# A change to a kernel

A Trainium2 kernel in raw Bass. Each change is traced through the code before it is run; then its result is given, and at the end why.

## The inputs

From the reference program:

~~~python
D_MODEL = 1024
BATCH = 1
SEQ = 512
DEPTH = 1
CHUNK = 64
D_CONV = 1024
CONV_WIDTH = 3
HEAD_DIM = 64
N_HEADS = 16
D_ATT = N_HEADS * HEAD_DIM
Q_BLOCK = 128
N_GROUPS = 4
EXPERTS_PER_GROUP = 8
N_EXPERTS = N_GROUPS * EXPERTS_PER_GROUP
TOP_K = 2
D_EXPERT = 512
MOE_BLOCK = 256
EPS = 1e-6
SPLITS = (D_CONV, D_CONV, D_CONV, D_ATT, D_ATT, D_ATT, N_HEADS, D_MODEL, D_MODEL)
D_IN_PROJ = sum(SPLITS)
DEPTH_2 = 2
RMS_EPS = 1e-6
M_HEADS = 4
M_HEAD_DIM = D_MODEL // 4
M_WIDTH = M_HEADS * M_HEAD_DIM
CONV_K = 4
P_GROUPS = 4
P_WINDOWS = (2, 4, 8, 16)
P_GROUP_DIM = D_MODEL // 4
P_WIDTH = P_GROUPS * P_GROUP_DIM
A_IN = 3 * M_WIDTH + 2 * M_HEADS + 2 * P_WIDTH
A_OUT_IN = M_WIDTH + P_WIDTH
C_HEADS = 8
QK_NOPE = 128
QK_ROPE = 64
QK_HEAD = QK_NOPE + QK_ROPE
V_HEAD = 128
Q_LORA = 384
KV_LORA = 256
C_WIDTH = C_HEADS * V_HEAD
C_IN = Q_LORA + KV_LORA + QK_ROPE + C_WIDTH
ROPE_THETA = 10000.0
N_A = (DEPTH_2 + 1) // 2
N_C = DEPTH_2 // 2
_drawn_inputs = setup_inputs
def setup_inputs(seed=0):
    out = dict(first_inputs(seed))
    for name, value in second_inputs(seed + 1).items():
        if name != "x":
            out[name + "_2"] = value
    return out
def setup_inputs(seed=0):
    import zlib
    import numpy as np
    out = dict(_drawn_inputs(seed))
    spreads = {}
    factors = {'conv_b': 3.604,
     'a_norm_g_2': 2.745,
     'a_conv_b_2': 4.515,
     'a_head_norm_g_2': 7.774,
     'a_skip_2': 8.0,
     'c_norm_g_2': 8.0,
     'c_q_norm_g_2': 8.0,
     'c_kv_norm_g_2': 8.0,
     'c_qn_g_2': 8.0,
     'c_kn_g_2': 8.0}
    for name, (base, spread) in spreads.items():
        noise = np.random.default_rng([zlib.crc32(name.encode()), seed]).standard_normal(out[name].shape)
        drawn = base * np.exp(spread * noise) if base else spread * noise
        out[name] = __import__('jax').numpy.asarray(drawn.astype(out[name].dtype))
    for name, factor in factors.items():
        out[name] = (out[name] * factor).astype(out[name].dtype)
    return out
~~~

## The kernel

This version passes the check below. Parts that the changes do not touch are left out, as marked.

~~~python
from contextlib import ExitStack
import numpy as np
import concourse.bass as bass
from concourse import mybir
F32 = mybir.dt.float32
F32R = mybir.dt.float32r
BF16 = mybir.dt.bfloat16
I32 = mybir.dt.int32
ALU = mybir.AluOpType
ACT = mybir.ActivationFunctionType
AX_X = mybir.AxisListType.X
P = 128
SEQ = 512
D = 1024
TT = SEQ // P
KC = D // P
EPS = 1e-6
MASKED = -1e30
H1, HD1 = 16, 64
NG, EPG = 4, 8
NE = NG * EPG
FE = 512
FC = FE // P
CAP = 64
SPLIT_KC = KC - 1
TOPK = 2
OVF = SEQ * TOPK // CAP - 1
NBLK = NE + OVF + 1
MH, MD = 4, 256
NPOOL = 4
CH, NOPE, ROPE, VH = 8, 128, 64, 128
LAG = 3
AHEAD = 2
PIECES = 4
QKH = NOPE + ROPE
# ... lines 36 to 42 stand in the diff
SLICE = 8192
RINGS = 3
BIG = 16384
A0 = BASE + 2 * RINGS * SLICE
V2_PAD = 128
MISC = A0 + 8 * BIG + V2_PAD
C_ID, C_UP, C_ONE, C_CAUSAL, C_CAUSALT, C_BLOCK, C_IOTA, C_INVF, C_RCNT, C_BACK, C_ROW, C_SPARE, C_END = (
    0, 128, 256, 384, 512, 640, 768, 832, 864, 928, 936, 944, 945)
VECS = ["norm_mix_g", "conv_w0", "conv_w1", "conv_w2", "conv_b", "norm_ffn_g", "a_norm_g", "a_conv_w0",
        "a_conv_w1", "a_conv_w2", "a_conv_w3", "a_conv_b", "a_head_norm_g", "a_skip", "a_pool_scale", "c_norm_g"]
V_QN = len(VECS) * KC
V_KVN = V_QN + QL // P
V_QG = V_KVN + KVL // P
V_KG = V_QG + 1
V_BF = V_KG + 1
V_BI = V_BF + 1
V_BG = V_BI + 1
V_END = V_BG + 1
TWO_PI = (6.28125, 0.0019350051879882812, 3.0199159819e-07)
ROUNDER = 12582912.0
def constants():
    c = np.zeros((P, C_END), np.float32)
    r = np.arange(P)
    c[:, C_ID:C_UP] = np.eye(P)
    c[:, C_UP:C_ONE] = r[:, None] < r[None, :]
    c[:, C_ONE:C_CAUSAL] = 1.0
    c[:, C_CAUSAL:C_CAUSALT] = np.where(r[None, :] > r[:, None], MASKED, 0.0)
    c[:, C_CAUSALT:C_BLOCK] = np.where(r[:, None] > r[None, :], MASKED, 0.0)
    c[:, C_BLOCK:C_IOTA] = np.where(r[None, :] // 64 > r[:, None] // 64, MASKED, 0.0)
    c[:, C_IOTA:C_INVF] = np.arange(CAP)
    c[:, C_BACK:C_ROW] = np.arange(EPG) - 64
    rows = np.arange(TOPK)[:, None] * SEQ + np.arange(TT)[None, :] * P
    c[:, C_ROW:C_SPARE] = rows.reshape(-1)[None, :] + r[:, None] + 1
    c[:, C_SPARE] = TOPK * SEQ + r + 1
    c[:, C_INVF:C_RCNT] = np.float32(10000.0) ** (-np.arange(0, ROPE, 2, dtype=np.float32) / np.float32(ROPE))
    for g in range(NPOOL):
        c[:, C_RCNT + 16 * g:C_RCNT + 16 * g + 16] = 1.0 / np.minimum(np.arange(16) + 1, 2 ** (g + 1))
    return c
def groups_of(key):
    return [(key, g) for g in range(2 * KC if key[0] == "v1" else KC)]
def slice_of(key):
    return {"q1": ("qk", key[1]), "k1": ("qk", key[1]), "v1": ("v1", key[1]), "gatt": ("gatt", key[1] // 2)}[key[0]]
def head_steps():
    n, steps, before = H1 * TT, [], ("qk", 0)
    after = {("qk", j): ("qk", j + 1) if j == 6 else ("gatt", j // 2) if j % 2 else ("v1", (j + 1) // 2) for j in range(1, 7)}
    after |= {("v1", s): ("qk", 2 * s + 1) for s in range(4)} | {("gatt", s): ("qk", 2 * s + 2) for s in range(3)}
    after |= {("qk", 6): ("v1", 3), ("v1", 3): ("qk", 7), ("qk", 7): ("gatt", 3), ("gatt", 3): ("att_out", 0)}
    for w in range(KC):
        beside = [("q1", w + 1), ("k1", w + 1)] if w < KC - 1 else []
        if w % 2 and w < KC - 1:
            beside += [("v1", (w + 1) // 2, tp) for tp in range(2)]
        elif w < KC - 2:
            beside += [("gatt", w), ("gatt", w + 1)]
        else:
            beside += [("gatt", w)]
        items = [8 * w + e for e in range(8)]
        if w == 0:
            items = [None] * AHEAD + items
        elif w == KC - 1:
            items = items + [None] * LAG
        groups = [g for key in beside for g in groups_of(key)]
        weight = [1 if key[0] == "v1" else 2 for key, _ in groups]
        place = [(sum(weight[:k + 1]) * len(items) - 1) // sum(weight) for k in range(len(groups))]
        for e, item in enumerate(items):
            here = [g for g, p in zip(groups, place) if p == e]
            done = [key for key, g in here if g == len(groups_of(key)) - 1]
            begun = []
            for key, _ in here:
                if slice_of(key) != before:
                    before = slice_of(key)
                    begun.append(before)
            steps.append([item, here, done, begun])
    steps.append([None, [], [], []])
    plan, pieces = [], []
    for t, (i, here, done, begun) in enumerate(steps):
        for b in begun:
            pieces += [(after[b], q) for q in range(PIECES)]
        now, pieces = pieces[:3], pieces[3:]
        k = t - AHEAD - LAG
        plan.append((i, here, done, now, k if 0 <= k < n else None, k - 1 if 0 <= k - 1 < n else None))
    assert not pieces
    return plan
def outputs_in_order():
# ... lines 126 to 158 left out
    for i in range(n + LAG + 1):
        o += ([("knT", 3, a) for a in range(2)] + [("kpT", 3)]) * (i == LAST_KEYS)
        o += [("PT3", i - LAG)] * (0 <= i - LAG < n) + [("O3", i - LAG - 1)] * (0 <= i - LAG - 1 < n) + [("S3", i)] * (i < n)
    o += [("OT3", j) for j in range(KC)] + [("out3", n, t) for n in range(2) for t in range(TT)]
    return {k: n for n, k in enumerate(o)}
def banks_of(order):
    beside = {key for _, _, done, _, _, _ in head_steps() for key in done}
    used, place, turn, dense = [0] * 8, {}, 0, 0
    for key in order:
        if key[0] == "S1":
            b = key[1] % 3
        elif key[0] == "PT1":
            b = 3 + key[1] % 2
        elif key[0] == "O1":
            b = 5
        elif key[0] == "mix_out":
            b = 4 * key[1] + key[2]
        elif key[0] in ("h2T", "x4T"):
            b = key[2]
        elif key[0] == "w_out2":
            b = 4 * key[1] + key[2]
        elif key[0] == "cin":
            b = 4 * (1 - key[1]) + key[2]
        elif key[0] == "z3":
            b = 4 + key[2]
        elif key[0] == "cT":
            b = key[1] % 4
        elif key[0] == "logits":
            b = 4
        elif key in beside:
# ... lines 189 to 196 left out
def build_kernel(nc, t):
    with ExitStack() as ctx:
# ... lines 199 to 654 left out
        def _(pool):
# ... lines 656 to 759 left out
            for h in range(CH):
# ... lines 761 to 763 left out
                elif h == 1:
# ... lines 765 to 774 left out
        def _(act):
# ... lines 776 to 805 left out
            def take_root(n):
                vars_[0] += 1
                act.wait_ge(var_made, vars_[0])
                nc.scalar.activation(root[:, 0:n], var[:, 0:n], ACT.Sqrt).then_inc(root_made, 1)
# ... lines 810 to 817 left out
            take_root(TT)
# ... lines 819 to 823 left out
            copy(up_b[:, :], const[:, C_UP:C_ONE]).then_inc(const_made, 1)
            copy(ones_b[:, :], const[:, C_ONE:C_CAUSAL]).then_inc(const_made, 1)
            for j in range(KC):
                evict_hi(("hT", 0, j), hT_hi[0][:, j, :], vcol("norm_mix_g", j))
            split(1, slices1)
            for jj in range(4):
                n = slice_no[("cc", jj)]
                for a in range(2):
                    j = 2 * jj + a
                    src = until_made(act, ("cc", j))
                    if j >= 2:
                        act.wait_ge(z_made, j - 1)
                    took(copy(cc_t[j % 2][:, :], src[:, :]), ("cc", j))
                for k in range(3):
                    split(n + 2 + k, slices1)
            for s in range(4):
                for j in (2 * s, 2 * s + 1):
                    src = until_made(act, ("gconv", j))
                    took(nc.scalar.activation(mixT[:, j, :], src[:, :], ACT.Sigmoid), ("gconv", j))
                split(slice_no[("gconv", s)] + 2, slices1)
            until_made(act, ("forget", 0))
            split(slice_no[("forget", 0)] + 2, slices1)
            for s in range(4):
                until_made(act, ("conv_out", 2 * s + 1))
                split(slice_no[("conv_out", s)] + 2, slices1)
                if s == 0:
                    act.wait_ge(sem("f_abs_made"), 1)
                    step(nc.scalar.activation(f_e[:, :], f_abs[:, :], ACT.Exp, scale=-1.0))
                    nc.scalar.activation(f_l[:, :], f_e[:, :], ACT.Ln, bias=1.0).then_inc(sem("f_log_made"), 1)
            def split_piece(n, q):
                if q == 0:
                    act.wait_ge(w_landed[n % RINGS], landings(n))
                copy(piece_view(w_hi, n, q), piece_view(raw, n, q)).then_inc(w_hi_made, 1)
            def v1_out(s, tp):
                src = until_made(act, ("v1", s, tp))
                took(copy(v1[:, 2 * tp:2 * tp + 2, 256 * s:256 * s + 256],
                          src[:, :].rearrange("p (t n) -> p t n", t=2)), ("v1", s, tp))
            def q1_high(j):
                src = until_made(act, ("q1", j))
                for x in range(2):
                    ins = copy(q_both[j % 2][x][half_rows(x), :], src[half_rows(x), :], HD1 ** -0.5)
                ins.then_inc(sem("qk_hi"), 1)
            def k1_high(j):
                src = until_made(act, ("k1", j))
                for x in range(2):
                    copy(k_high[j % 2][x][half_rows(1 - x), :], src[half_rows(x), :])
                    ins = copy(k_high[j % 2][x][half_rows(x), :], src[half_rows(x), :])
                ins.then_inc(sem("qk_hi"), 1)
            for tp in range(2):
                v1_out(0, tp)
            split(slice_no[("v1", 0)] + 2, slices1)
            q1_high(0)
            k1_high(0)
            for i, _, done, now, pt, _ in plan:
                for key, q in now:
                    split_piece(slice_no[key], q)
                if i is not None:
                    keys = (i % TT + 1) * P
                    act.wait_ge(sem("max1_made"), i + 1)
                    if i >= 4:
                        act.wait_ge(results, order[("PT1", i - 4)] + 1)
                    if i >= 8:
                        until_taken(act, ("O1", i - 8))
                    took(nc.scalar.activation(p_t[i % 4][:, 0:keys], bank_of(("S1", i))[:, 0:keys], ACT.Exp,
                                              bias=neg_max[:, i % 8:i % 8 + 1], accum_out=row_sum[:, i % 8:i % 8 + 1]), ("S1", i))
                for key in done:
                    if key[0] == "v1":
                        v1_out(*key[1:])
                    elif key[0] == "q1":
                        q1_high(key[1])
                    elif key[0] == "k1":
                        k1_high(key[1])
                    else:
                        src = until_made(act, key)
                        took(copy(gattT[:, key[1], :], src[:, :]), key)
                if pt is not None and pt % 2 == 0:
                    keys = (pt % TT + 1) * P
                    src = until_made(act, ("PT1", pt))
                    if pt >= 2:
                        act.wait_ge(results, order[("O1", pt - 2)] + 1)
# ... lines 904 to 918 stand in the diff
                            act.wait_ge(results, order[(PT, i - 4)] + 1)
                        if i >= 8:
                            until_taken(act, (O, i - 8))
# ... lines 922 to 928 stand in the diff
                until_taken(act, ("gatt", j))
                nc.scalar.activation(gattT[:, j, :], gattT[:, j, :], ACT.Sigmoid).then_inc(sem("gatt_made"), 1)
            for s in range(4):
                until_made(act, ("att_out", 2 * s + 1))
                split(slice_no[("att_out", s)] + 2, slices1)
            def mix_squares(n, tt):
                until_taken(act, ("mix_out", n, tt))
                squares(x1_tok[:, tt, 512 * n:512 * n + 512], sq_junk[:, :], tt * 2 + n)
            def h2T_out(h, tt):
                src = until_made(act, ("h2T", h, tt))
                took(copy(h2T[:, tt, 4 * h:4 * h + 4, :], src[:, :].rearrange("p (c n) -> p c n", c=4)), ("h2T", h, tt))
            split_wide("mix_out", 0, KC, slices1)
            for tt in range(TT):
                mix_squares(0, tt)
            step(nc.scalar.activation(mark[:, 3:4], const[:, C_ONE:C_ONE + 1], ACT.Sqrt))
            for tt in range(TT):
                h2T_out(0, tt)
            for tt in range(TT):
                mix_squares(1, tt)
                if tt >= 1:
                    h2T_out(1, tt - 1)
            take_root(TT)
            act.wait_ge(sem("h2_rstd"), 1)
            for tt in range(TT):
                copy(h2g[:, tt, :], h2g[:, tt, :], rstd[:, tt:tt + 1]).then_inc(sem("h2_rows"), 1)
            act.wait_ge(sem("router_e1"), 1)
            nc.scalar.activation(eg[:, :, :], cand_g[:, :, :], ACT.Exp).then_inc(sem("router_e2"), 1)
            act.wait_ge(sem("router_e3"), 1)
            nc.scalar.activation(sm[:, 6, 0:4], sm[:, 5, 0:4], ACT.Exp).then_inc(sem("router_e4"), 1)
            def gate_high(e, p, half):
                if half == 0:
                    act.wait_ge(gate_done, each(e, 1))
                    act.wait_ge(gate_landed[p], each((e[0], e[1] - p), 8, 16))
                cs = slice(half * KC // 2, min(half * KC // 2 + KC // 2, SPLIT_KC))
                copy(gate_hi[:, cs, :], ring_gate[p][:, cs, :]).then_inc(gate_hi_made, 1)
            def up_high(e, p):
                act.wait_ge(up_done, each(e, 1))
                act.wait_ge(up_landed[p], each((e[0], e[1] - p), 8, 16))
                for half in range(2):
                    cs = slice(half * KC // 2, min(half * KC // 2 + KC // 2, SPLIT_KC))
                    copy(up_hi[:, cs, :], ring_up[p][:, cs, :]).then_inc(up_hi_made, 1)
            def down_high(e, p):
                act.wait_ge(down_done, each(e, 1))
                act.wait_ge(down_landed[p], each((e[0], e[1] - p), 8, 16))
                for half in range(2):
                    cs = slice(half * FC // 2, (half + 1) * FC // 2)
                    copy(down_hi[:, cs, :], ring_down[p][:, cs, :]).then_inc(down_hi_made, 1)
            def x_high(e, p):
                if p == 0:
                    act.wait_ge(x_turned, e[1] // 2 + 1 if e[0] is None else e[0] + (e[1] // 2 + 1))
                copy(xs[p][:, :, 0:CAP], turned_of(p)).then_inc(x_hi_made, 1)
            def silu(e):
                act.wait_ge(sums_done, each(e, 1, 1))
                nc.scalar.activation(sg[:, :, :], bank[1][:, 0:FC * CAP].rearrange("p (f c) -> p f c", f=FC), ACT.Silu)\
                    .then_inc(silu_made, 1)
            def hx_high(e):
                act.wait_ge(gated_made, each(e, 1, 1))
                copy(hxs[:, :, 0:CAP], hx[:, :, :]).then_inc(hx_hi_made, 1)
            def gate_copy(e):
                act.wait_ge(gate_done, each(e, 1, 1))
                copy(g_sb[:, :], bank[2][:, :]).then_inc(gate_out, 1)
            def up_copy(e):
                act.wait_ge(up_done, each(e, 1, 1))
                copy(u_sb[:, :], bank[4][:, :]).then_inc(up_out, 1)
            def y_lows(e):
                act.wait_ge(down_done, each(e, 1, 1))
                copy(y_low[:, 0:512], bank[6][CAP:2 * CAP, :])
                copy(y_low[:, 512:1024], bank[7][CAP:2 * CAP, :]).then_inc(y_low_made, 1)
            def period(e, p):
                silu(expert(e, -1))
                gate_high(expert(e, 1), 1 - p, 0)
                hx_high(expert(e, -1))
                gate_copy(e)
                x_high(expert(e, 1), 1 - p)
                gate_high(expert(e, 1), 1 - p, 1)
                up_copy(e)
                up_high(expert(e, 1), 1 - p)
                y_lows(expert(e, -1))
                down_high(e, p)
            gate_high((None, 0), 0, 0)
# ... lines 1009 to 1061 left out
            take_root(2 * TT)
# ... lines 1063 to 1126 left out
            take_root(TT * MH)
# ... lines 1128 to 1162 left out
                    took(copy(px_t[j % 2][:, :], src[:, :]), ("xp", j))
                name, k = (("xp", 2), ("xp", 3), ("zp", 0), ("zp", 1))[s]
                until_made(act, (name, 2 * k + 1))
                split(slice_no[(name, k)] + 2, n_slices)
            for s in range(4):
                for j in (2 * s, 2 * s + 1):
                    src = until_made(act, ("zp", j))
                    took(nc.scalar.activation(zpT[:, j, :], src[:, :], ACT.Silu), ("zp", j))
                if s >= 2:
                    split(slice_no[("zp", s)] + 2, n_slices)
            until_made(act, ("pool", KC - 1))
            split(slice_no[("pool", 0)] + 2, n_slices)
            def x4_squares(n, tt):
                until_taken(act, ("w_out2", n, tt))
                squares(x4_tok[:, tt, 512 * n:512 * n + 512], sq_junk2[:, :], tt * 2 + n)
            def x4T_high(h, tt):
                src = until_made(act, ("x4T", h, tt))
                copy(hT_hi[2][:, 4 * h:4 * h + 4, tt * P:(tt + 1) * P], src[:, :].rearrange("p (c n) -> p c n", c=4)).then_inc(hi_made, 1)
            split_wide("w_out2", 0, 2 * KC, n_slices)
            for tt in range(TT):
                x4_squares(0, tt)
            for b in range(3):
                split(slice_no[("w_out2", 1, b)] + 2, n_slices)
                if b == 1:
                    for tt in range(TT):
                        x4T_high(0, tt)
                act.wait_ge(sem("half_used"), half_turn[("w_out2", 1, b)])
            for tt in range(TT):
                x4_squares(1, tt)
                if tt >= 1:
                    x4T_high(1, tt - 1)
            take_root(TT)
            x4T_high(1, TT - 1)
            split(slice_no[("w_out2", 1, 3)] + 2, n_slices)
            act.wait_ge(sem("r3_made"), 1)
            for s in range(2):
                split_wide("cin", s, KC, n_slices)
                for tt in range(TT):
                    src = until_made(act, ("cin", s, tt))
                    took(copy(c_tok[:, tt, CIN * s:CIN * s + CIN], src[:, 0:CIN], r_fin[:, tt:tt + 1]), ("cin", s, tt))
            for s in range(2):
                for tt in range(TT):
                    until_taken(act, ("cin", s, tt))
            for tt in range(TT):
                squares(c_tok[:, tt, 0:QL], sq_junk[:, 0:QL], tt)
                squares(c_tok[:, tt, QL:QL + KVL], sq_junk[:, 0:KVL], TT + tt)
                squares(c_tok[:, tt, QL + KVL:], sq_junk[:, 0:ROPE], 2 * TT + tt)
            take_root(2 * TT)
            act.wait_ge(sem("angle_made"), 1)
            nc.scalar.activation(cs_t[:, 1, :, :], ang[:, :, :], ACT.Sin).then_inc(sem("sines"), 1)
            act.wait_ge(sem("angle_made"), 2)
            nc.scalar.activation(cs_t[:, 0, :, :], ang_k[:, :, :], ACT.Sin).then_inc(sem("sines"), 1)
            for n in range(2):
                split_wide("z3", n, KC, n_slices)
                for tt in range(TT):
                    src = until_made(act, ("z3", n, tt))
                    took(nc.scalar.activation(o3_tok[:, tt, 512 * n:512 * n + 512], src[:, :], ACT.Silu, scale=r_fin[:, tt:tt + 1]),
                         ("z3", n, tt))
                if n == 0:
                    for j in range(5):
                        evict_hi(("cT", j), cT_hi[:, j, :], vec[:, V_QN + j:V_QN + j + 1])
            def turned(key, dst, gain=1.0):
                src = until_made(act, key)
                took(copy(dst, src[:, :], gain), key)
            def evict_k(s):
                turned(("knT", s, 0), knT[:, 2 * s, :], vec[:, V_KG:V_KG + 1])
                turned(("knT", s, 1), knT[:, 2 * s + 1, :], vec[:, V_KG:V_KG + 1])
                turned(("kpT", s), kpT[:, s, :])
            def key_squares(s):
                act.wait_ge(sem("sq_used"), 2 * s + 1)
                nc.scalar.activation(sq_t[0][:, :, :, 0:NOPE], kb[:, :, :, :], ACT.Square).then_inc(sem("sq_made"), 1)
            def rope_keys(h):
                until_taken(act, ("kpT", h // 2))
                if h >= 2:
                    act.wait_ge(results, order[("S3", TT * (h - 2) + TT - 1)] + 1)
                else:
                    act.wait_ge(sem("q_roped"), 1)
                for x in (h % 2, 1 - h % 2):
                    ins = copy(rope_k[h % 2][half_rows(x), :], kpT[half_rows(h % 2), h // 2, :])
                ins.then_inc(sem("rope_k_made"), 1)
            def among3(i):
                if i % TT == 0 and i // TT + 1 < CH:
# ... lines 1245 to 1255 stand in the diff
                    until_taken(act, ("qnT", s - 1, 1))
                    act.wait_ge(sem("q_roped"), s)
                for tt in range(TT):
                    src = until_made(act, ("uq", s, tt))
                    took(copy(qb[:, tt, :, :], src[:, 0:2 * QKH].rearrange("p (h n) -> p h n", h=2)), ("uq", s, tt))
                if s < 3:
                    split(slice_no[("uq", s)] + 2, n_slices)
                for tt in range(TT):
                    until_taken(act, ("uq", s, tt))
                if s >= 1:
                    act.wait_ge(sem("sq_used"), 2 * s)
                nc.scalar.activation(sq_t[0][:, :, :, :], qb[:, :, :, :], ACT.Square).then_inc(sem("sq_made"), 1)
                if s >= 1:
                    evict_k(s - 1)
                for tt in range(TT):
                    src = until_made(act, ("ukv", s, tt))
                    kv = src[:, :].rearrange("p (h n) -> p h n", h=2)
                    step(copy(kb[:, tt, :, :], kv[:, :, 0:NOPE]))
                    took(copy(v3[:, tt, 2 * s:2 * s + 2, :], kv[:, :, NOPE:]), ("ukv", s, tt))
                if s < 3:
                    split(slice_no[("ukv", s)] + 2, n_slices)
                    key_squares(s)
                    take_root(16)
# ... lines 1279 to 1285 stand in the diff
                evict_hi(("OT3", j), yT3_hi[:, j, :])
            for n in range(2):
                split_wide("out3", n, KC, n_slices)
        @block.tensor
        def _(pe):
            def parts3(out, sh, sl, mh, ml, start, stop):
                pe.matmul(out, sh, mh, start=start, stop=False)
                pe.matmul(out, sh, ml, start=False, stop=False)
                return pe.matmul(out, sl, mh, start=False, stop=stop)
            def weights(n):
                pe.wait_ge(w_hi_made, splits_before(n + 1))
                pe.wait_ge(w_lo_made, splits_before(n + 1))
                return ring_view(w_hi, n), ring_view(w_lo, n)
            def feature_major(name, s, key, xh, xl, ready=None):
                wh, wl = weights(slice_no[(name, s)])
                for a in range(2):
                    k = key(2 * s + a)
                    out = open_bank(pe, k)
                    for c in range(KC):
                        if ready and s == 0 and a == 0:
                            ready(c)
                        ins = parts3(out[:, :], wh[:, c, a * P:(a + 1) * P], wl[:, c, a * P:(a + 1) * P],
                                     xh[:, c, :], xl[:, c, :], c == 0, c == KC - 1)
                    ins.then_inc(results, 1)
            def token_major(name, s, n, xh, xl, ready=None):
                wh, wl = weights(slice_no[(name, s)])
                for tp in range(2):
                    out = open_bank(pe, (name, s, tp))
                    for a in range(2):
                        tk = slice((2 * tp + a) * P, (2 * tp + a + 1) * P)
                        for c in range(KC):
                            if ready and s == 0 and tp == 0 and a == 0:
                                ready(c)
                            ins = parts3(out[:, a * n:(a + 1) * n], xh[:, c, tk], xl[:, c, tk], wh[:, c, :], wl[:, c, :],
                                         c == 0, c == KC - 1)
                    ins.then_inc(results, 1)
            def token_wide(name, n, cols, terms, ready=None, before={}, after=None, tile_ready=None, between={}):
                banks = [bank_of((name, n, tt)) for tt in range(TT)]
                for b, (xh, xl, c0) in enumerate(terms):
                    if b in before:
                        before[b]()
                    wh, wl = weights(slice_no[(name, n, b)])
                    for tt in range(TT):
                        tk = slice(tt * P, (tt + 1) * P)
                        if b == 0:
                            open_bank(pe, (name, n, tt))
                        if tile_ready:
                            tile_ready(b, tt)
                        for c in range(4):
                            if ready and n == 0 and tt == 0:
                                ready(c0 + c)
                            ins = parts3(banks[tt][:, 0:cols], xh[:, c0 + c, tk], xl[:, c0 + c, tk], wh[:, c, :], wl[:, c, :],
                                         b == 0 and c == 0, b == len(terms) - 1 and c == 3)
                        if b == len(terms) - 1:
                            ins.then_inc(results, 1)
                            if after:
                                after(tt)
                        if (b, tt) in between:
                            between[(b, tt)]()
                        if b < len(terms) - 1 and tt == TT - 1:
                            ins.then_inc(sem("half_used"), 1)
            def chunk_taken(name, *rest):
                return lambda c: until_taken(pe, (name, *rest, c))
            def narrow(key, xh, xl):
                w_both, _ = weights(slice_no[key])
                out = open_bank(pe, key)
                for c in range(KC):
                    pe.matmul(out[:, :], w_both[:, c, :], xh[:, c, :], start=c == 0, stop=False)
                    ins = pe.matmul(out[:, :], w_both[:, c, :], xl[:, c, :], start=False, stop=c == KC - 1)
                ins.then_inc(results, 1)
            def transposes(key, pieces):
                out = open_bank(pe, key)
                at_ = 0
                for src, n in pieces:
                    ins = pe.transpose(out[0:src.shape[-1], at_:at_ + n], src, ident)
                    at_ += n
                ins.then_inc(results, 1)
            def normed_turn(r, key, src, then=None):
                pe.wait_ge(normed, r + 1)
                for j in range(KC):
# ... lines 1366 to 1374 left out
            def attention(n_items, S, PT, O, scores, p_buf, pT_buf, v_of, width, ahead):
                for i in range(n_items + LAG + 1):
                    ahead(i)
                    k = i - LAG
                    if 0 <= k < n_items:
                        until_taken(pe, (S, k))
                        transposes((PT, k), [(p_buf[k % 4][:, b * P:(b + 1) * P], P) for b in range(k % TT + 1)])
                    k = i - LAG - 1
                    if 0 <= k < n_items:
# ... lines 1384 to 1388 left out
                    if i < n_items:
# ... lines 1390 to 1761 left out
            def ahead3(i):
                if i == LAST_KEYS:
# ... lines 1764 to 1790 left out
        def _(dve):
# ... lines 1792 to 1797 left out
            def split(n, end):
# ... lines 1799 to 1805 left out
                elif first_gained <= n < end_gained:
# ... lines 1807 to 1944 left out
            for i, _, done, now, pt, o in plan:
# ... lines 1946 to 1953 left out
                for key in done:
                    if key[0] == "q1":
                        q1_low(key[1])
                    elif key[0] == "k1":
# ... lines 1958 to 1971 left out
            def attention(n_items, S, PT, O, max_of, pT_buf, gate_of, width, among):
                for i in range(n_items + LAG + 1):
                    k = i - LAG
                    if 0 <= k < n_items and k % 2 == 1:
# ... lines 1976 to 1980 left out
                    k = i - LAG - 1
                    if 0 <= k < n_items:
# ... lines 1983 to 1986 left out
                    if i < n_items:
# ... lines 1988 to 1992 left out
                        among(i)
# ... lines 1994 to 2421 left out
            for tt in range(TT):
                V.tensor_scalar(c_tok[:, tt, 0:QL], c_tok[:, tt, 0:QL], rstd[:, tt:tt + 1], None, ALU.mult).then_inc(sem("c_normed"), 1)
                V.tensor_scalar(c_tok[:, tt, QL:QL + KVL], c_tok[:, tt, QL:QL + KVL], rstd[:, TT + tt:TT + tt + 1], None, ALU.mult)\
                    .then_inc(sem("c_normed"), 1)
            dve.wait_ge(sem("sines"), 2)
            dve.wait_ge(sem("gr_loaded"), 32)
            bc = lambda a: a.unsqueeze(1).to_broadcast([P, TT, HALF])
            both = lambda a: a.unsqueeze(2).to_broadcast([P, TT, 2, HALF])
            def rope_tables(k):
                for n, (c, half) in enumerate(((0, 0), (1, 1), (0, 1), (1, 0))):
                    ins = V.tensor_tensor(qtab[:, n, :, :], cs_t[:, c, :, :], bc(gr[:, k, half * HALF:(half + 1) * HALF]), ALU.mult)
                step(ins)
            rope_tables(1)
            k1_, k2_ = c_tok[:, :, QL + KVL:QL + KVL + HALF], c_tok[:, :, QL + KVL + HALF:]
            ra, rb = rp_a[:, 0:TT, :], rp_b[:, 0:TT, :]
            for dst, (a, ta, b, tb, op) in ((kpe[:, :, 0:HALF], (k1_, 0, k2_, 1, ALU.subtract)),
                                            (kpe[:, :, HALF:], (k2_, 2, k1_, 3, ALU.add))):
                V.tensor_tensor(ra, a, qtab[:, ta, :, :], ALU.mult)
                step(V.tensor_tensor(rb, b, qtab[:, tb, :, :], ALU.mult))
                step(V.tensor_tensor(dst, ra, rb, op))
            rope_tables(0)
            for n in range(2):
                split_wide("z3", n, KC, n_slices)
                if n == 0:
                    for j in range(5):
                        evict_lo(("cT", j), cT_hi[:, j, :], cT_lo[:, j, :], vec[:, V_QN + j:V_QN + j + 1])
            rs = rstd[:, :].rearrange("p (k t h) -> p k t h", k=2, h=2)
            def key_squares(s):
                dve.wait_ge(sem("sq_made"), 2 * s + 2)
                V.tensor_reduce(ssq[:, 8:16].rearrange("p (t h) -> p t h", h=2), sq_t[0][:, :, :, 0:NOPE], AX_X, ALU.add)\
                    .then_inc(sem("sq_used"), 1)
                dve.wait_ge(sem("sq_used"), 2 * s + 2)
                k_ssq = ssq[:, 8:16].rearrange("p (t h) -> p t h", h=2)
                step(V.tensor_tensor(k_ssq, k_ssq, kpes[:, 0:TT].unsqueeze(2).to_broadcast([P, TT, 2]), ALU.add))
                norms[0] += 1
                V.tensor_scalar(var[:, 0:16], ssq[:, 0:16], 1.0 / QKH, EPS, ALU.mult, ALU.add).then_inc(var_made, 1)
            def key_factors(s):
                newton_steps(16)
                step(V.tensor_scalar(rq[:, :, 2 * s:2 * s + 2], rs[:, 0, :, :], C_SCALE, None, ALU.mult))
            def key_rows(s):
                if s >= 1:
                    until_taken(dve, ("kpT", s - 1))
                for h in range(2):
                    V.tensor_tensor(kb[:, :, h, :], kb[:, :, h, :], rs[:, 1, :, h:h + 1].to_broadcast([P, TT, NOPE]), ALU.mult)
            def key_ropes(s):
                step(V.tensor_tensor(kr[:, :, 0, :], kpe[:, :, :], rs[:, 1, :, 0:1].to_broadcast([P, TT, ROPE]), ALU.mult))
                V.tensor_tensor(kr[:, :, 1, :], kpe[:, :, :], rs[:, 1, :, 1:2].to_broadcast([P, TT, ROPE]), ALU.mult)\
                    .then_inc(sem("k_normed"), 1)
            for s in range(4):
                if s < 3:
                    split(slice_no[("uq", s)] + 2, n_slices)
                dve.wait_ge(sem("sq_made"), 2 * s + 1)
                V.tensor_reduce(ssq[:, 0:8].rearrange("p (t h) -> p t h", h=2), sq_t[0][:, :, :, :], AX_X, ALU.add)\
                    .then_inc(sem("sq_used"), 1)
                if s >= 1:
                    until_taken(dve, ("qpT", s - 1))
                q_a, q_b = qb[:, :, :, NOPE:NOPE + HALF], qb[:, :, :, NOPE + HALF:]
                ra4 = rp_a[:, :, :].rearrange("p (t h) n -> p t h n", h=2)
                rb4 = rp_b[:, :, :].rearrange("p (t h) n -> p t h n", h=2)
                for a, ta, b, tb, op, dst in ((q_a, 0, q_b, 1, ALU.subtract, qr[:, :, :, 0:HALF]),
                                              (q_b, 2, q_a, 3, ALU.add, qr[:, :, :, HALF:])):
                    V.tensor_tensor(ra4, a, both(qtab[:, ta, :, :]), ALU.mult)
                    step(V.tensor_tensor(rb4, b, both(qtab[:, tb, :, :]), ALU.mult))
                    if dst.shape == qr[:, :, :, HALF:].shape and op == ALU.add:
                        V.tensor_tensor(dst, ra4, rb4, op).then_inc(sem("q_roped"), 1)
                        dve.wait_ge(sem("q_roped"), s + 1)
                    else:
                        step(V.tensor_tensor(dst, ra4, rb4, op))
                if s < 3:
                    split(slice_no[("ukv", s)] + 2, n_slices)
                    key_squares(s)
                    key_factors(s)
                    key_rows(s)
                    key_ropes(s)
            def max3(i, src):
                step(V.tensor_reduce(neg_max[:, i % 8:i % 8 + 1], src, AX_X, ALU.max, negate=True))
                V.tensor_tensor(nb3[:, i % 8:i % 8 + 1], neg_max[:, i % 8:i % 8 + 1], rq[:, i % TT, i // TT:i // TT + 1], ALU.mult)\
                    .then_inc(sem("max3_made"), 1)
            def among3(i):
                if i == 2:
# ... lines 2502 to 2512 stand in the diff
                until_taken(dve, ("z3", h // 4, tt))
                zv = o3_tok[:, tt, h * VH:(h + 1) * VH]
                return V.scalar_tensor_tensor(out=zv, in0=o, scalar=inv, in1=zv, op0=ALU.mult, op1=ALU.mult)
            attention(CH * TT, "S3", "PT3", "O3", max3, pT3_t, gate3, VH, among3)
            for j in range(KC):
                evict_lo(("OT3", j), yT3_hi[:, j, :], yT3_lo[:, j, :])
            for n in range(2):
                split_wide("out3", n, KC, n_slices)
                for tt in range(TT):
                    src = until_made(dve, ("out3", n, tt))
                    xv = x4_tok[:, tt, 512 * n:512 * n + 512]
                    took(V.tensor_tensor(xv, src[:, :], xv, ALU.add), ("out3", n, tt))
def kernel(**inputs):
    import concourse.bacc as bacc
    from concourse.bass_utils import run_bass_kernel_spmd
    a = {k: np.asarray(v) for k, v in inputs.items()}
    cols = lambda v: np.ascontiguousarray(v.reshape(-1, P).T)
    pad = lambda v: np.concatenate([v, np.zeros(P - len(v), v.dtype)])[:, None]
    vec_of = {
        "norm_mix_g": a["norm_mix_g"], "conv_b": a["conv_b"], "norm_ffn_g": a["norm_ffn_g"], "a_norm_g": a["a_norm_g_2"][0],
        "a_conv_b": a["a_conv_b_2"][0], "a_head_norm_g": a["a_head_norm_g_2"][0], "a_skip": a["a_skip_2"][0],
        "a_pool_scale": a["a_pool_scale_2"][0], "c_norm_g": a["c_norm_g_2"][0],
        **{f"conv_w{i}": a["conv_w"][i] for i in range(3)},
        **{f"a_conv_w{i}": a["a_conv_w_2"][0, i] for i in range(4)},
    }
    router = np.concatenate([a["w_router_group"], a["w_router_expert"].transpose(1, 0, 2).reshape(D, NE)], axis=1)
    w_forget, w_gates = np.zeros((D, P), np.float32), np.zeros((D, P), np.float32)
    w_forget[:, 0:H1] = a["w_in"][:, 6 * D:6 * D + H1]
    w_gates[:, 0:MH] = a["a_w_in_2"][0][:, 2 * D:2 * D + MH]
    w_gates[:, LO:LO + MH] = a["a_w_in_2"][0][:, 2 * D + MH:2 * D + 2 * MH]
    chunks = lambda w: w.reshape(KC, P, -1).transpose(1, 0, 2)
    arrays = {
        "x": a["x"][0],
        "w_forget": chunks(w_forget),
        "w_gates": chunks(w_gates),
        "consts": constants(),
        "vecs": np.concatenate([cols(vec_of[n]) for n in VECS] + [
            cols(a["c_q_norm_g_2"][0]), cols(a["c_kv_norm_g_2"][0]), cols(a["c_qn_g_2"][0, :NOPE]), cols(a["c_kn_g_2"][0, :NOPE]),
            pad(a["b_forget"]), pad(a["a_b_if_2"][0, :MH]), pad(a["a_b_if_2"][0, MH:])], axis=1),
        "positions": np.ascontiguousarray(a["positions_2"][0].reshape(TT, P).T),
        "w_router": chunks(router),
        "norm_final_g": a["norm_final_g"],
        "c_qn_rope_g": a["c_qn_g_2"][0, NOPE:],
        "c_kn_rope_g": a["c_kn_g_2"][0, NOPE:],
        "w_in": a["w_in"], "w_conv_out": a["w_conv_out"], "w_att_out": a["w_att_out"], "w_out": a["w_out"],
        "w_e_gate": a["w_e_gate"], "w_e_up": a["w_e_up"], "w_e_down": a["w_e_down"],
        "a_w_in": a["a_w_in_2"][0], "a_w_q": a["a_w_q_2"][0], "a_w_k": a["a_w_k_2"][0], "a_w_v": a["a_w_v_2"][0],
        "a_pool_w": a["a_pool_w_2"][0], "a_w_out": a["a_w_out_2"][0], "c_w_in": a["c_w_in_2"][0], "c_w_uq": a["c_w_uq_2"][0],
        "c_w_ukv": a["c_w_ukv_2"][0], "c_w_out": a["c_w_out_2"][0],
    }
    arrays = {k: np.ascontiguousarray(v) for k, v in arrays.items()}
    nc = bacc.Bacc("TRN2", target_bir_lowering=False, num_devices=1)
    t = {k: nc.dram_tensor(f"in_{k}", v.shape, mybir.dt.from_np(v.dtype), kind="ExternalInput").ap() for k, v in arrays.items()}
    t["out"] = nc.dram_tensor("out_x", (SEQ, D), F32, kind="ExternalOutput").ap()
    build_kernel(nc, t)
    r = run_bass_kernel_spmd(nc, [{f"in_{k}": v for k, v in arrays.items()}], core_ids=[0])
    return r.results[0]["out_x"].reshape(1, SEQ, D)
~~~

## The check

Each version is built for the chip and then run in the instruction-level simulator with its race detector on. The run must end, and the outputs must be finite and agree with the reference within bounds. A version can fail by a data race, a semaphore race, a deadlock, NaN or inf, wrong values, a read of memory that it has not written, or a refusal by the build. The simulator fills memory that was never written with NaN and refuses most reads of bytes that still belong to an earlier tile.

## Change 1, to the kernel above

~~~diff
--- before.py
+++ after.py
@@ -36,7 +36,7 @@
 QL, KVL = 384, 256
 CIN = (QL + KVL + ROPE) // 2
 HALF = ROPE // 2
-LAST_KEYS = 9
+LAST_KEYS = 10
 C_SCALE = QKH ** -0.5
 LO = 32
 BASE = 16512
@@ -904,15 +904,16 @@
                     took(copy(pT_t[0][:, 0:pt % TT + 1, :], src[:, 0:keys].rearrange("p (k q) -> p k q", q=P)), ("PT1", pt))
             split(slice_no[("att_out", 1)], slices1)
             def attention(n_items, S, PT, O, p_buf, pT_buf, bias_made, scale, among):
-                for i in range(n_items + LAG):
-                    k = i - LAG
+                for step_ in range(n_items + LAG):
+                    among(step_)
+                    k, i = step_ - LAG, step_ - 1
                     if k >= 0 and k % 2 == 0:
                         keys = (k % TT + 1) * P
                         src = until_made(act, (PT, k))
                         if k >= 2:
                             act.wait_ge(results, order[(O, k - 2)] + 1)
                         took(copy(pT_buf[k % 2][:, 0:k % TT + 1, :], src[:, 0:keys].rearrange("p (k q) -> p k q", q=P)), (PT, k))
-                    if i < n_items:
+                    if 0 <= i < n_items:
                         keys = (i % TT + 1) * P
                         act.wait_ge(bias_made, i + 1)
                         if i >= 4:
@@ -922,7 +923,6 @@
                         s_, b_ = scale(i)
                         took(nc.scalar.activation(p_buf[i % 4][:, 0:keys], bank_of((S, i))[:, 0:keys], ACT.Exp,
                                                   bias=b_, scale=s_, accum_out=row_sum[:, i % 8:i % 8 + 1]), (S, i))
-                        among(i)
             for j in range(KC):
                 evict_hi(("OT1", j), o1T_hi[:, j, :])
             for j in range(KC):
@@ -1245,11 +1245,9 @@
                     rope_keys(i // TT + 1)
                 if i == 1:
                     key_squares(3)
-                elif i == 3:
-                    take_root(16)
                 elif i == LAST_KEYS:
                     evict_k(3)
-                elif i in (3 * TT, 4 * TT):
+                elif i in (3 * TT + 2, 4 * TT + 2):
                     split(slice_no[("out3", 0, i // TT - 3)], n_slices)
             for s in range(4):
                 if s >= 1:
@@ -1279,7 +1277,8 @@
                 turned(("qnT", s, 0), qnT[:, 2 * s, :], vec[:, V_QG:V_QG + 1])
                 turned(("qnT", s, 1), qnT[:, 2 * s + 1, :], vec[:, V_QG:V_QG + 1])
                 turned(("qpT", s), qpT[:, s, :])
-            rope_keys(0)
+                if s == 2:
+                    rope_keys(0)
             attention(CH * TT, "S3", "PT3", "O3", p3_t, pT3_t, sem("max3_made"),
                       lambda i: (rq[:, i % TT, i // TT:i // TT + 1], nb3[:, i % 8:i % 8 + 1]), among3)
             for j in range(KC):
@@ -2502,11 +2501,11 @@
                     key_squares(3)
                 elif i == 4:
                     key_factors(3)
-                elif i == 5:
+                elif i == 6:
                     key_rows(3)
-                elif i == 6:
+                elif i == 8:
                     key_ropes(3)
-                elif i in (3 * TT, 4 * TT):
+                elif i in (3 * TT + 2, 4 * TT + 2):
                     split(slice_no[("out3", 0, i // TT - 3)], n_slices)
             def gate3(k, o, inv):
                 h, tt = k // TT, k % TT
~~~

### Trace

1. The diff, hunk by hunk.
 - `LAST_KEYS` goes from 9 to 10. It places the `knT`/`kpT` transposes of pair 3 in `outputs_in_order`, in PE's `ahead3`, and in ScalarE's `evict_k(3)`.
 - ScalarE `attention`: the loop variable becomes `step_`, `among(step_)` moves to the top, and the exponential runs for `i = step_ - 1`. It touches `p_buf`, `row_sum`, S banks, PT banks and `pT_buf`.
 - ScalarE `among3`: the branch `elif i == 3: take_root(16)` is deleted, and the two `out3` splits move from steps 12 and 16 to 14 and 18. The branch touches `var`, `root`, `var_made` and `root_made`.
 - `rope_keys(0)` moves from after the pair loop to the end of trip s = 2. It touches `rope_k[0]`, `kpT` and `rope_k_made`.
 - VectorE `among3`: `key_rows(3)` moves from 5 to 6, `key_ropes(3)` from 6 to 8, and the splits move from 12, 16 to 14, 18.

2. `LAST_KEYS`. The list uses `i == LAST_KEYS`, and PE and ScalarE use the same name, so all three move together. At i = 10 the order holds knT, kpT, then PT3 7, O3 6, S3 10. VectorE produces the normed keys at its item 8 (`key_ropes(3)`, `k_normed`), which lies before. Pair 3 serves heads 6 and 7, whose scores start at item 24. This closes on order, provided VectorE reaches item 8.

3. ScalarE loop, by hand. With n = 32 and LAG = 3, `step_` runs 0 to 34.
 - Step 0: among(0), k = -3, i = -1, nothing else.
 - Step 1: among(1), exponential of item 0.
 - Step 3: k = 0, the copy of PT3 0 after `until_made`; the transpose needs exponential 0, issued at step 1. Then exponential 2.
 - Step 10: among(10), k = 7 is odd so it is VectorE's, exponential 9, which waits for PT 5.
 - Step 32: exponential 31. Step 34: k = 31 is odd, i = 33 is blocked by `i < n_items`. The last even k is 30, at step 33.
 Every item is handled once. Does an exponential now come too late for a wait before it on ScalarE? PT k at step k+3 needs the exponential of step k+1, which is earlier in the queue. No cycle arises here.

4. `among` at steps past 31: 32 % 4 = 0, but 32 // 4 + 1 = 9 fails `< CH`; the named steps are 1, 10, 14, 18. At step 4 `rope_keys(2)` waits for S3 3, which PE issues at its own step 3. If S3 3 needs its bank released by an earlier exponential, item 2 was done at step 3, so no self-wait appears with three or more S banks. The bank rule for S3 is left out, so the exact count is not shown.

5. `rope_keys(0)` at s = 2. It waits `until_taken(act, ("kpT", 0))`, and `evict_k(0)` ran in trip s = 1, so the data is there. `q_roped >= 1` has been met, since s = 2 already waited for `act.wait_ge(sem("q_roped"), s)`. The increment of `rope_k_made` still precedes that of head 1, so the count order is kept. Whether `rope_k[0]` shares bytes with something live in trip s = 3 is decided by address lines left out.

6. The deleted `take_root(16)`. Which waits went with it? Its body is `vars_[0] += 1`, `act.wait_ge(var_made, vars_[0])`, then `nc.scalar.activation(root[...], var[...], ACT.Sqrt).then_inc(root_made, 1)`. Is another root taken for pair 3? In the pair loop the call stands under `if s < 3:` with `split` and `key_squares(s)`, so it runs for s = 0, 1, 2 only. The tail of trip s = 3 evicts qnT and qpT. ScalarE's `among3` for step 1 calls its own `key_squares(3)`, which is only a Square with `sq_made`. After attention come `evict_hi` and `split_wide`, with no root. So pair 3 has no square root on ScalarE anywhere.

7. Does VectorE still ask for it? At item 2 `key_squares(3)` runs: it waits `sq_made >= 8`. The increments are 1+2s+... : each of s = 0..3 gives one q Square (4), keys 0..2 give 3, and step 1 of attention gives the eighth. It passes. Then `norms[0] += 1` and `var[:, 0:16]` is written with `then_inc(var_made, 1)`. At item 4 `key_factors(3)` calls `newton_steps(16)`, unchanged by the diff. Its body is left out. `norms[0]` counts norms exactly as `vars_[0]` counts roots, and the root is the start value for refining `rstd`; here the consumer on VectorE of this ScalarE result likely waits on `root_made` for that count. With R roots before, `root_made` stops at R while `norms[0]` is R + 1.

8. Follow the stall. VectorE reaches item 4 in `among`: S3 4 is available and max 4 is made, then it waits for `root_made >= R + 1`. ScalarE passes step 5 (exponential 4) and then step 6, where exponential 5 waits for `max3_made >= 6`, which VectorE never gives. PE runs out of transposes and banks. No later instruction increments `root_made`, so nothing can free VectorE. If the unseen function did not wait, the refinement would start from pair 2's roots and heads 6 and 7 would get unsuitable factors, so this route would still not be sound, but the counter points to the wait.

9. The splits at 14 and 18. Both engines move alike, and the slices feed `out3`, which follows attention. Neither is reached before the stall.

10. The moved `key_rows(3)` and `key_ropes(3)` keep their order behind `key_factors(3)` and ahead of PE's step 10. They bring no fault of their own.

11. Weighing. The missing `root_made` increment for pair 3 is certain on every schedule and met at VectorE's item 4. An alias race on `rope_k[0]` is only possible and rests on unseen lines. The forecast is that the run hangs in the last attention, with VectorE waiting on the square root that nobody issues.

Verdict before the run: it deadlocks (chance of passing: 3 in 100).

### Result

The version deadlocked.

~~~text
DeadlockException: Deadlock detected!
simulate(): machine quiescent with 37 timeline(s) still parked — deadlock:
  core 0 I-10111: parked on SemWait { wait: SyncWait { sync_type: semaphore, id: 106, ant_name: Some("drained5"), wait_mode: sem_ge_imm, wait_value: Some(102), wait_reg: None }, receive_overhead_ns: 29 }
  core 0 I-13588: parked on SemWait { wait: SyncWait { sync_type: semaphore, id: 123, ant_name: Some("root_made"), wait_mode: sem_ge_imm, wait_value: Some(10), wait_reg: None }, receive_overhead_ns: 7 }
[cut]
~~~

## Trying a fix

Step 6 found it. `root_made` at 10 is VectorE's wait for pair 3: the printed `take_root` calls number nine without the deleted one. The `drained5` wait for 102 is likely downstream; the message is cut. ScalarE must issue the tenth root before step 6.

~~~diff
--- before.py
+++ after.py
@@ -1246,4 +1246,6 @@
                 if i == 1:
                     key_squares(3)
+                elif i == 4:
+                    take_root(16)
                 elif i == LAST_KEYS:
                     evict_k(3)
~~~

At step 4 the root waits for `var_made` from VectorE's item 2, which needs nothing ScalarE issues later. It raises `root_made` to 10, so item 4 passes `key_factors(3)` and supplies the maximum for exponential 4. `rope_keys(2)` runs first and needs S3 3, whose bank should have been freed by then. Remaining risks, hidden by the stall, are bytes shared with `rope_k[0]` and bank order around `LAST_KEYS`; both rest on left-out lines. Chance of passing: 87 in 100.

The patched version passed the check.

The pass confirms that the restored root cures the stall; no order beyond that wait is added, and of the change only the deletion of the root is given up. No chip ran it. "supplies the maximum for exponential 4" is loose by one: by step 8, max 4 precedes `key_factors(3)`, so exponential 5 was held. "before step 6" is too strict: the top of step 6 precedes exponential 5. "hidden by the stall" does not fit `rope_k[0]` in trip s = 3, since that trip runs before the stall. The bank claims rest on left-out lines.

## Why change 1 failed

A wait for a count on a semaphore raised by 1 at a time needs that many increments, a rule that the code and the message bear out. Before the change, `elif i == 3: take_root(16)` supplied pair 3's increment, which `if s < 3:` keeps out of the pair loop. On a chip it would hang too, since the Trainium skill on debugging hangs lists unsatisfiable semaphore waits as a cause. A chip was not run.

The trace in hindsight. Steps 6 and 7 decided it: the only root for pair 3 was deleted, while `norms[0]` still advanced. The count R that step 7 left open is 9.

Step 7 inferred the wait inside `newton_steps`, whose lines are left out; the parked wait fits that, though the message names neither the function nor the engine. Step 8's order of max 4 before `among` also rests on left-out lines. Step 4's bank count stayed open. For step 5's possible alias of `rope_k[0]`, the patched version keeps the early `rope_keys(0)` and passes with the race detector on, so the simulator found no race there.

To carry over. When a change adds, moves or removes an increment of a counted semaphore, directly or through a helper call, count the increments that can come before each wait against the count that it waits for. Include the trips that a branch leaves out of a loop, as `if s < 3:` does here.
